# A change to a kernel

A Trainium2 kernel in raw Bass. Each change is traced through the code before it is run; then its result is given, and at the end why.

## The inputs

From the reference program:

~~~python
D_MODEL = 2048
BATCH = 1
SEQ = 256
DEPTH = 1
CHUNK = 64
PLE_DIM = 256
DN_HEADS = 16
DN_HEAD_DIM = 128
DN_WIDTH = DN_HEADS * DN_HEAD_DIM
SHORT_CONV = 4
CONV_CH = D_MODEL
CONV_KERNEL = 31
N_BRANCHES = 2
EPS = 1e-6
IN_SIZES = (3 * DN_WIDTH,
            DN_WIDTH,
            DN_HEADS,
            DN_HEADS,
            2 * CONV_CH,
            CONV_CH,
            N_BRANCHES * D_MODEL)
IN_COLS = sum(IN_SIZES)
N_HEADS = 16
QK_NOPE_DIM = 128
ROPE_DIM = 64
V_HEAD_DIM = 128
Q_LORA_RANK = 512
KV_LORA_RANK = 512
MLA_WIDTH = N_HEADS * V_HEAD_DIM
CONV_WIDTH = D_MODEL
CONV_K = 3
ROPE_THETA = 10000.0
RMS_EPS = 1e-6
BLOCK_Q = 128
IN_SPLIT = [
    Q_LORA_RANK,
    KV_LORA_RANK,
    ROPE_DIM,
    MLA_WIDTH,
    CONV_WIDTH,
    CONV_WIDTH,
    CONV_WIDTH,
    CONV_WIDTH,
    D_MODEL,
    D_MODEL,
]
IN_TOTAL = sum(IN_SPLIT)
_drawn_inputs = setup_inputs
def setup_inputs(seed=0):
    out = dict(first_inputs(seed))
    for name, value in second_inputs(seed + 1).items():
        if name != "x":
            out[name + "_2"] = value
    return out
def setup_inputs(seed=0):
    import zlib
    import numpy as np
    out = dict(_drawn_inputs(seed))
    spreads = {}
    factors = {'b_gate': 8.0,
     'b_dw': 2.892,
     'ln_b': 6.536,
     'pre_norm_g_2': 2.822,
     'q_a_norm_g_2': 8.0,
     'kv_a_norm_g_2': 8.0,
     'post_norm_g_2': 5.432}
    for name, (base, spread) in spreads.items():
        noise = np.random.default_rng([zlib.crc32(name.encode()), seed]).standard_normal(out[name].shape)
        drawn = base * np.exp(spread * noise) if base else spread * noise
        out[name] = __import__('jax').numpy.asarray(drawn.astype(out[name].dtype))
    for name, factor in factors.items():
        out[name] = (out[name] * factor).astype(out[name].dtype)
    return out
~~~

## The kernel

This version passes the check below. Parts that the changes do not touch are left out, as marked.

~~~python
from contextlib import ExitStack
import concourse.bass as bass
from concourse import mybir
ALU = mybir.AluOpType
ACT = mybir.ActivationFunctionType
AX = mybir.AxisListType
F32 = mybir.dt.float32
F32R = mybir.dt.float32r
I32 = mybir.dt.int32
P = 128
TOK = 256
TT = TOK // P
# ... lines 13 to 28 left out
SEQ_CHUNK = 64
# ... lines 30 to 33 left out
NCH = TOK // SEQ_CHUNK
SCAN = 2 * (NCH - 1)
CHUNK_ROWS = [slice(c * SEQ_CHUNK, (c + 1) * SEQ_CHUNK) for c in range(TOK // 2 // SEQ_CHUNK)]
# ... lines 37 to 141 left out
        self.eng, self.sem, self.n = eng, sem, 0
# ... lines 143 to 145 left out
    def wait(self, lag=0):
# ... lines 147 to 160 left out
def build_layer(nc, t, out):
# ... lines 162 to 164 left out
    def sem(name):
        if name not in sems:
            sems[name] = ctx.enter_context(nc.semaphore(name))
        return sems[name]
# ... lines 169 to 186 left out
    with ctx:
# ... lines 188 to 192 left out
        lvl = sb("lvl", [P, LEVELS, SEQ_CHUNK])
        m1u = sb("m1u", [P, SEQ_CHUNK])
        tri_c, ident_c = sb("tri_c", [P, SEQ_CHUNK]), sb("ident_c", [P, SEQ_CHUNK])
# ... lines 196 to 253 left out
        with ExitStack() as st:
# ... lines 255 to 271 left out
            decT, xs, bf, uinv, tinv = [s1(n, [P, TT, GH, SEQ_CHUNK]) for n in ("decT", "xs", "bf", "uinv", "tinv")]
            qkT = s1("qkT", [P, TT, GH, SEQ_CHUNK])
            state = s1("state", [P, GH, DK])
            oh, ol = s1("oh", [P, GH, TOK], F32R), s1("ol", [P, GH, TOK], F32R)
            gm, us, wT, otok, osq = xs, qd, kbT, qT, kT
# ... lines 277 to 324 left out
        X = ctx.enter_context(nc.psum_tensor("aux", [P, 4, NB], F32))
# ... lines 326 to 328 left out
        def used(ph, hl, i=0):
# ... lines 330 to 334 left out
        def _(sp):
# ... lines 336 to 345 left out
            def load_block(ph, bl, w, col, i=0, cl=None):
                cl = 4 * bl if cl is None else cl
                for c in range(KT // CHUNK_KT):
                    load(ph, cl + c, w[:, CHUNK_KT * c:CHUNK_KT * (c + 1), bass.ds(col, NB)], i)
# ... lines 350 to 396 left out
            with sp.Fori(0, NJ) as i:
# ... lines 398 to 402 left out
                for n, col in enumerate((C2_CG, C2_CIN, C2_ZC, C2_BG)):
                    load_block(ph, None, w_in2, i * NB + col, i, cl=4 + 4 * n)
# ... lines 405 to 419 left out
        def _(pool):
# ... lines 421 to 444 left out
            for m in (same, tri_incl, strict_lo):
                c.link(g.memset(m[:], 1.0))
                v = m[:].rearrange("p (b s) -> p b s", s=SEQ_CHUNK)
                c.link(g.affine_select(out=v, in_=v, compare_op=ALU.is_ge, fill=0.0, base=0,
                                       pattern=[[-SEQ_CHUNK, P // SEQ_CHUNK], [0, SEQ_CHUNK]], channel_multiplier=1))
                c.link(g.affine_select(out=v, in_=v, compare_op=ALU.is_ge, fill=0.0, base=SEQ_CHUNK - 1,
                                       pattern=[[SEQ_CHUNK, P // SEQ_CHUNK], [0, SEQ_CHUNK]], channel_multiplier=-1))
# ... lines 452 to 456 left out
            for n in range(2):
                c.link(g.memset(half_ones[n * SEQ_CHUNK:(n + 1) * SEQ_CHUNK, n, :], 1.0))
# ... lines 459 to 473 left out
            for rows_ in CHUNK_ROWS:
                c.inc(g.tensor_copy(lvl[rows_], lvl_wide[rows_, :, rows_]))
                c.inc(g.tensor_copy(m1u[rows_], m1u_wide[rows_, rows_]))
                c.inc(g.tensor_copy(tri_c[rows_], tri_incl[rows_, rows_]))
# ... lines 478 to 529 left out
            def delta_out(d):
                pool.wait_ge(sem("oT_lo"), 2 * (d + 1))
# ... lines 532 to 636 left out
        def _(act):
# ... lines 638 to 648 left out
            def sig(ins, name, value):
                ins.then_inc(sem(name), 1)
                act.wait_ge(sem(name), value)
# ... lines 652 to 838 left out
            def delta(hl, dv):
# ... lines 840 to 862 left out
                if hl == 16:
                    bank_copies(us, (0, 1), "uw_done", dv, "uw_ready", 4)
                    for n, r in enumerate(CHUNK_ROWS):
                        act.wait_ge(sem("uw_done"), dv(4, TT + n + 1))
                        sig(nc.scalar.copy(wT[:, :, :, r].rearrange("p t h i -> p (t h) i"), X[:, 2 + n].rearrange("p (m i) -> p m i", i=SEQ_CHUNK)),
# ... lines 868 to 888 left out
                if hl == 30:
                    act.wait_ge(sem("oT_tr"), dv(1, 1))
                    for q in range(2):
                        sig(A(oh[:, 2 * q:2 * q + 2], X[:, q].rearrange("p (a b) -> p a b", a=2), ACT.Copy, scale=pc2[:, R2_DN:R2_DN + 1]),
                            "oT_hi", dv(2, q + 1))
# ... lines 894 to 1153 left out
        def _(dve):
            c = Chain(dve, sem("dve_order"))
            V = nc.vector
            TC2 = TT * GH
            def sig(ins, name, value):
                ins.then_inc(sem(name), 1)
                dve.wait_ge(sem(name), value)
# ... lines 1161 to 1169 left out
            def over(ap, n):
                return ap.unsqueeze(2).to_broadcast([P, ap.shape[1], n])
            def rep(ap, n):
                return ap.unsqueeze(1).to_broadcast([P, n, ap.shape[1]])
            th = lambda tile: tile[:].rearrange("p t h d -> p (t h) d")
            col = lambda k: dcol[:, k].rearrange("p t h -> p (t h)")
            flat = lambda tile: tile[:].rearrange("p a b -> p (a b)")
            banks = lambda b: X[:, b:b + 2].rearrange("p b (h d) -> p (b h) d", h=GH)
            chunks = lambda b: X[:, b].rearrange("p (m d) -> p m d", d=SEQ_CHUNK)
# ... lines 1179 to 1248 left out
            def decays_in():
# ... lines 1250 to 1254 left out
                c.link(V.tensor_tensor(a_in, ba[:, :, HEADS:2 * HEADS], rep(ba_const[:, 1, :], TT), ALU.add))
# ... lines 1256 to 1259 left out
            def decays_log():
# ... lines 1261 to 1264 left out
                c.link(V.scalar_tensor_tensor(glog[:], ba_tmp[:, 5], -1.0, rep(ba_const[:, 0, :], TT), ALU.mult, ALU.mult))
# ... lines 1266 to 1322 left out
                    if hl == 4:
                        dve.wait_ge(sem("upad_ready"), i + 1)
                    if hl == 8:
                        gate_bias(0, ph, 0, i, i + 1)
                    if hl == 16:
                        gate_bias(1, ph, 1, i, i + 1)
                    conv_steps(steps, hl, 4, 31)
                c.wait()
                dve.sem_inc(sem("conv_done"), 1)
                glu(ph, 3, i, freed(ph, 2, i), i + 1)
                c.restart()
            ph = PH["GT3"]
            LAST = NJ - 1
            steps = [(k, a, LAST) for k in range(1, TAPS) for a in range(CT)]
            tap.apart = CT
            for hl in range(ph.hn):
                ahead(ph, hl)
                if hl == 0:
                    c.link(V.tensor_copy(pcw[:], pc[:, LAST * CT:, 0:TAPS + 1]))
                    rope_angles()
                if hl == 3:
                    rope_cosines()
                if hl == 4:
                    dve.wait_ge(sem("upad_ready"), NJ)
                if hl == 8:
                    gate_bias(0, ph, 0, 0, NJ)
                conv_steps(steps, hl, 4, 44)
            gate_bias(1, ph, 1, 0, NJ)
            ph = PH["ZB"]
            def z_gate(j):
                dve.wait_ge(sem("tanh_ready"), TANH_ZB + j + 1)
                gated(lambda x: sz0[:, x], lambda x: th0[:, x], j % 2, used(PH["ZB"], 8 * j + 7), freed(PH["ZB"], j))
            q4 = lambda tile, q: tile[:, CT * q:CT * (q + 1)]
            row4 = rep(rows[:], CT)
            def ln_centered(q):
                dve.wait_ge(sem("rows_ready"), 2)
                V.tensor_tensor(q4(y, q), q4(y, q), row4, ALU.subtract).then_inc(sem("ln_centered"), 1)
            def ln_norm(q):
                dve.wait_ge(sem("rows_ready"), 3)
                dve.wait_ge(sem("ln_centered"), NJ)
                V.tensor_tensor(q4(y, q), q4(y, q), row4, ALU.mult).then_inc(sem("ln_norm"), 1)
            for hl in range(ph.hn):
                ahead(ph, hl)
                if at_block(hl, 1) is not None:
                    z_gate(at_block(hl, 1))
                conv_steps(steps, 16 + hl, 4, 44)
                if 16 + hl == 44:
                    c.wait()
                    dve.sem_inc(sem("conv_done"), 1)
                if hl == LN_MEAN + 2:
                    ln_centered(0)
            c.restart()
            ph = PH["QKVZ"]
            def own(ph, hl, i, tap0=0):
                if hl == 0:
                    for n in range(3):
                        c.link(V.tensor_copy(wq4[:, n], pc[:, bass.ds(i * GH, GH), R_SC + n:N_ROWS:3]))
                    if tap0:
                        dve.sem_inc(sem("once_ready"), 1)
                for n, (_, _, _, (conv, conv_end), silu, back) in enumerate(OWN):
                    if hl == conv:
                        dve.wait_ge(sem("cpad_ready"), i * 3 + (n + 1))
                        if tap0:
                            dve.wait_ge(sem("tap0_ready"), n + 1)
                    if conv <= hl <= conv_end:
                        steps, m = [(k, h) for k in range(tap0, SHORT) for h in range(GH)], conv_end - conv + 1
                        for k, h in steps[len(steps) * (hl - conv) // m:len(steps) * (hl - conv + 1) // m]:
                            c.wait(GH - 1)
                            win, w = cpad[:, h, k:k + TOK], wq4[:, n, h, k:k + 1]
                            if k == 0:
                                c.inc(V.tensor_scalar(cy[:, h], win, w, None, ALU.mult))
                            else:
                                c.inc(V.scalar_tensor_tensor(cy[:, h], win, w, cy[:, h], ALU.mult, ALU.add))
                    if hl == conv_end:
                        c.wait()
                        dve.sem_inc(sem("conv4_done"), 1)
                    if hl == silu and n < 2:
                        dve.wait_ge(sem("cth_ready"), i * 3 + (n + 1))
                        sig(V.scalar_tensor_tensor(flat(cth), flat(cth), 1.0, flat(cy), ALU.add, ALU.mult), "s_ready", i * 2 + (n + 1))
                    if hl == back + 2 and n < 2:
# ... lines 1403 to 1418 stand in the diff
                if hl == 8:
                    c.inc(V.tensor_tensor(th(kbe), th(ktok), over(col(4), DK), ALU.mult))
                if hl == 10:
                    sig(V.tensor_tensor(th(ke), th(ktok), over(col(5), DK), ALU.mult), "k_scaled", dv(1, 1))
                    c.wait()
                if hl == 1:
                    dve.wait_ge(sem("kbT_tr"), dv(1, 1))
                    sig(V.tensor_copy(th(kbT), banks(2)), "kbT_ready", dv(1, 1))
                if hl == 3:
                    dve.wait_ge(sem("B_done"), dv(1, 1))
                    dve.wait_ge(sem("decT_ready"), dv(1, 1))
                    sig(V.tensor_tensor(th(bf), chunks(2), th(decT), ALU.mult), "bf_ready", dv(1, 1))
                    c.inc(V.tensor_tensor(th(decT), th(decT), rep(tri_c[:], TC2), ALU.mult))
                    c.link(V.tensor_tensor(th(xs), th(bf), rep(m1u[:], TC2), ALU.mult))
                    sig(V.tensor_tensor(th(uinv), rep(ident_c[:], TC2), th(xs), ALU.subtract), "uinv_ready", dv(1, 1))
                if hl == 4:
                    dve.wait_ge(sem("qdT_tr"), dv(1, 1))
                    sig(V.tensor_copy(th(qdT), banks(2)), "qdT_ready", dv(1, 1))
                if hl == 5:
                    dve.wait_ge(sem("qk_done"), dv(1, 1))
                    sig(V.tensor_tensor(th(qkT), chunks(0), th(decT), ALU.mult), "qkT_ready", dv(1, 1))
                def v_silu(x):
                    dve.wait_ge(sem("cth_ready"), dv(3, 3))
                    at = slice(x * P, (x + 1) * P)
                    v = flat(cth).rearrange("p (h n) -> p h n", h=GH)[:, :, at]
                    sig(V.scalar_tensor_tensor(v, v, 1.0, cy[:, :, at], ALU.add, ALU.mult), "v_ready", dv(2, x + 1))
                for l in range(LEVELS):
                    if hl == 6 + 2 * l:
                        dve.wait_ge(sem("lx_done"), dv(LEVELS, l + 1))
                        sig(V.tensor_tensor(th(xs), chunks(0), rep(lvl[:, l, :], TC2), ALU.mult), "xs_ready", dv(LEVELS, l + 1))
                    if hl == 7 + 2 * l:
                        dve.wait_ge(sem("ly_done"), dv(LEVELS, l + 1))
                        s = 4 << l
                        late = lambda ap: ap.rearrange("p m (b s) -> p (m b) s", s=s)[:, :, s // 2:]
                        early = lambda ap: ap.rearrange("p m (b s) -> p (m b) s", s=s)[:, :, 0:s // 2]
                        ins = V.tensor_tensor(late(th(uinv)), late(th(uinv)), late(chunks(0)), ALU.subtract)
                        if l < LEVELS - 1:
                            c.inc(ins)
                            ins = V.tensor_tensor(early(th(tinv)), early(th(tinv)), early(chunks(2)), ALU.subtract)
                        sig(ins, "inv_ready", dv(LEVELS, l + 1))
                        c.wait()
                if hl in (6, 7):
                    v_silu(hl - 6)
                for n in range(NCH):
                    x, (rows, out_rows) = n // 2, scan_rows(n)
                    if hl == 17 + 2 * n and n:
                        dve.wait_ge(sem("scan_done"), dv(SCAN, 2 * n))
                        for h in (0, GH // 2):
                            v = us[rows, x, h:h + GH // 2].rearrange("p h d -> p (h d)")
                            ins = V.tensor_tensor(v, v, X[out_rows[h], 0, h * DK:(h + GH // 2) * DK], ALU.subtract)
                            if h == 0:
                                c.inc(ins)
                        sig(ins, "scan_ready", dv(SCAN, 2 * n))
                        c.wait()
                    if hl == 18 + 2 * n and n < NCH - 1:
                        dve.wait_ge(sem("scan_done"), dv(SCAN, 2 * n + 1))
                        if n == 0:
                            sig(V.tensor_copy(state[:].rearrange("p h d -> p (h d)"), X[:, 0]), "scan_ready", dv(SCAN, 1))
                        else:
                            for h in range(GH):
                                ins = V.scalar_tensor_tensor(state[:, h], state[:, h], degl[:, x, n % 2, h:h + 1],
                                                             X[:, 0, h * DK:(h + 1) * DK], ALU.mult, ALU.add)
                                if h < GH - 1:
                                    c.inc(ins)
                            sig(ins, "scan_ready", dv(SCAN, 2 * n + 1))
                            c.wait()
                if hl == 25:
                    dve.wait_ge(sem("o_sq"), dv(2, 1))
                    sig(V.tensor_reduce(col(11), th(osq), AX.X, ALU.add), "o_square", dv(1, 1))
                if hl == 28:
                    dve.wait_ge(sem("o_sq"), dv(2, 2))
                    sig(V.tensor_tensor(th(otok), th(otok), th(sz), ALU.mult), "o_gated", dv(1, 1))
                if hl == 31:
                    for q in range(2):
                        dve.wait_ge(sem("oT_hi"), dv(2, q + 1))
                        sig(V.scalar_tensor_tensor(ol[:, 2 * q:2 * q + 2], X[:, q].rearrange("p (a b) -> p a b", a=2), pc2[:, R2_DN:R2_DN + 1],
                                                   oh[:, 2 * q:2 * q + 2].bitcast(F32), ALU.mult, ALU.subtract), "oT_lo", dv(2, q + 1))
            dve.wait_ge(sem("gate_out"), 32 * NJ)
            dve.wait_ge(sem("mask_ready"), MASK_LVL)
            c.link(V.memset(cpad[:, :, 0:SHORT - 1], 0.0))
# ... lines 1499 to 1574 left out
            def mix_gain(j):
                js = slice(j * NB, (j + 1) * NB)
                dve.wait_ge(acc_free[j % 2], freed(PH["MIX"], j))
                c.link(V.tensor_tensor(mix[:, :, js], mix[:, :, js], rep(gpost[:, js], TT), ALU.mult))
# ... lines 1579 to 1621 left out
            def ple_gain(j):
                js = slice(j * NB, (j + 1) * NB)
                c.link(V.tensor_tensor(gained(j), e[:, :, js], rep(gple[:, js], TT), ALU.mult))
# ... lines 1625 to 1709 left out
            for i in range(ph.iters):
                for hl in range(ph.hn):
# ... lines 1712 to 1722 left out
                    if hl == 5:
                        dve.wait_ge(acc_free[1], freed(ph, 1, i))
                        for x in range(TT):
                            q = qst[:, x].rearrange("p (h d) -> p h d", h=GH)
                            rope(q[:, :, NOPE:NOPE + ROPE // 2], q[:, :, NOPE + ROPE // 2:], qr[:, x], rep(cos_t[:, x], GH), rep(sin_t[:, x], GH),
# ... lines 1728 to 1732 left out
                    if hl == 12:
                        dve.wait_ge(sem("sc_done"), i + 1)
                        c.link(V.tensor_tensor(sc[:], X[:, 0:GH, 0:SCORES], rep(amask[:], GH), ALU.add))
# ... lines 1736 to 1743 left out
                    if hl == 19:
                        dve.wait_ge(sem("pv_done"), i + 1)
                        dve.wait_ge(sem("ost_free"), i + 1)
                        sig(V.tensor_tensor(th(ost), banks(0), over(rec[:].rearrange("p t h -> p (t h)"), VD), ALU.mult), "ost_ready", i + 1)
# ... lines 1748 to 1813 left out
            def out_gain(j):
                js = slice(j * NB, (j + 1) * NB)
                dve.wait_ge(acc_free[j % 2], freed(PH["OUT"], j))
                c.link(V.tensor_tensor(outst[:, :, js], outst[:, :, js], rep(gpost2[:, js], TT), ALU.mult))
# ... lines 1818 to 1836 left out
        def _(pe):
# ... lines 1838 to 1911 left out
                channels_first(cols(u), 0).then_inc(sem("uT_tr"), 1)
            x_transposed(0)
            x_transposed(1)
            ph = PH["GLU0"]
            for hl in range(ph.hn):
                pe.wait_ge(sem("op_lo"), 2 * OP_HT + hl + 1)
                model_half(ph, hl, 0, r1)
                if hl + 2 < KT // 2:
                    x_transposed(hl + 2)
            narrow(PH["BA"], r1, 2 * HEADS, 3)
            ph = PH["GLU1"]
            for hl in range(ph.hn):
                model_half(ph, hl, 0, r1)
                if hl == 0:
                    pe.wait_ge(sem("prep_ready"), PREP_NARROW)
                    narrow_tr(narrow_t, 2 * HEADS, 3).then_inc(sem("rows_tr"), 1)
                if hl == 1:
                    rows_transposed()
                if hl == 4:
                    log_decays()
            ph = PH["GLU"]
            with pe.Fori(0, ph.iters) as i:
                for hl in range(ph.hn):
                    model_half(ph, hl, i, r1)
                    if hl == 2:
                        u_transposed(ph, i)
            ph = PH["GT3"]
            for hl in range(ph.hn):
                model_half(ph, hl, 0, r1)
                if hl == 2:
                    u_transposed(ph, 0)
            ph = PH["ZB"]
            def part_sums(tile, kt):
                r = CHUNK_ROWS[kt % 2]
                return T.matmul(X[r, 0, 0:TOK], ones_mean[:, 0:SEQ_CHUNK], tile, start=kt < 2, stop=kt >= KT - 2)
            def z_transposed(j):
                pe.wait_ge(acc_free[j % 2], freed(PH["ZB"], j))
                channels_first(cols(sz0), 2).then_inc(sem("zT_tr"), 1)
            for hl in range(ph.hn):
                model_half(ph, hl, 0, r1)
                if at_block(hl, 2) is not None:
                    z_transposed(at_block(hl, 2))
                if hl == LN_MEAN:
                    pe.wait_ge(sem("conv_done"), NJ + 1)
                    for kt in range(KT):
                        ins = part_sums(y[:, kt], kt)
                    ins.then_inc(sem("small_done"), 1)
                if hl == LN_MEAN + 1:
                    pe.wait_ge(sem("rows_ready"), 1)
                    T.matmul(X[:, 1, 0:TOK], ones_mean[:], rows[:], start=True, stop=True).then_inc(sem("small_done"), 1)
            ph = PH["QKVZ"]
            def own(ph, hl, i):
                for n, (_, to_channels, _, _, _, back) in enumerate(OWN):
                    if hl == to_channels:
                        pe.wait_ge(acc_free[n % 2], freed(ph, n, i))
                        if n == 1:
                            pe.wait_ge(sem("tok_ready"), i * 2 + 1)
                        channels_first(cols(praw), OWN_BANKS[n]).then_inc(sem("ch_tr"), 1)
                    if hl == back and n < 2:
                        pe.wait_ge(sem("s_ready"), i * 2 + (n + 1))
                        pf = cth[:].rearrange("p a b -> p (a b)")
                        for x in range(TT):
                            for h in range(GH):
                                ins = T.transpose(X[:, 2 + x, h * DK:(h + 1) * DK], pf[:, h * TOK + x * P:h * TOK + (x + 1) * P], ident[:])
                        ins.then_inc(sem("tok_tr"), 1)
            PAIRS = [(x, h) for x in range(TT) for h in range(GH)]
            def per_chunk(bank, lhsT, rhs):
                for m, (x, h) in enumerate(PAIRS):
                    for r in CHUNK_ROWS:
                        ins = T.matmul(X[r, bank, m * SEQ_CHUNK:(m + 1) * SEQ_CHUNK], lhsT(x, h, r), rhs(x, h, r), start=True, stop=True)
                return ins
            def rows_of(tile):
                return lambda x, h, r: tile[r, x, h]
            def columns_of(tile):
                return lambda x, h, r: tile[:, x, h, r]
            def per_head_tr(bank, src, name=None):
                for x, h in PAIRS:
                    ins = T.transpose(X[:, bank + x, h * P:(h + 1) * P], src[:, x, h], ident[:])
                    if name is not None and h == GH - 1:
                        ins.then_inc(sem(name), 1)
# ... lines 1992 to 1997 stand in the diff
                    per_head_tr(2, kb).then_inc(sem("kbT_tr"), 1)
                if hl == 1:
                    pe.wait_ge(sem("kT_ready"), dv(2, 2))
                    pe.wait_ge(sem("gm_ready"), dv(1, 1))
                    T.matmul(X[:, 0], strict_lo[:], gm[:].rearrange("p t h i -> p (t h i)"), start=True, stop=True).then_inc(sem("decay_done"), 1)
                if hl == 2:
                    pe.wait_ge(sem("kbT_ready"), dv(1, 1))
                    per_chunk(2, columns_of(kT), columns_of(kbT)).then_inc(sem("B_done"), 1)
                if hl == 3:
                    pe.wait_ge(sem("decT_ready"), dv(1, 1))
                    pe.wait_ge(sem("q_scaled"), dv(1, 1))
                    per_head_tr(0, qtok, "qT_tr")
                    pe.wait_ge(sem("bf_ready"), dv(1, 1))
                    per_head_tr(2, qd).then_inc(sem("qdT_tr"), 1)
                if hl == 4:
                    pe.wait_ge(sem("qT_ready"), dv(2, 2))
                    per_chunk(0, columns_of(kT), columns_of(qT)).then_inc(sem("qk_done"), 1)
                    pe.wait_ge(sem("uinv_ready"), dv(1, 1))
                    pe.wait_ge(sem("qdT_ready"), dv(1, 1))
                    per_chunk(2, rows_of(uinv), lambda x, h, r: ident[r, r]).then_inc(sem("tinv_tr"), 1)
                for l in range(LEVELS):
                    if hl == 5 + 2 * l:
                        if l == 0:
                            pe.wait_ge(sem("qkT_ready"), dv(1, 1))
                            pe.wait_ge(sem("tinv_ready"), dv(1, 1))
                        else:
                            pe.wait_ge(sem("inv_ready"), dv(LEVELS, l))
                        per_chunk(0, rows_of(bf), rows_of(tinv)).then_inc(sem("lx_done"), 1)
                    if hl == 6 + 2 * l:
                        pe.wait_ge(sem("xs_ready"), dv(LEVELS, l + 1))
                        ins = per_chunk(0, rows_of(xs), rows_of(uinv))
                        if l < LEVELS - 1:
                            if hl == 10 and i is not None:
                                pe.wait_ge(sem("cpad_ready"), i * 3 + 1)
                            ins = per_chunk(2, rows_of(uinv), rows_of(xs))
                        ins.then_inc(sem("ly_done"), 1)
                if hl in (7, 9):
                    x = (hl - 7) // 2
                    pe.wait_ge(sem("v_ready"), dv(2, x + 1))
                    if x:
                        pe.wait_ge(sem("vb_ready"), dv(2, x))
                    for h in range(GH):
                        at = h * TOK + x * P
                        ins = T.transpose(X[:, 1, h * DK:(h + 1) * DK], cth[:].rearrange("p a b -> p (a b)")[:, at:at + P], ident[:])
                    ins.then_inc(sem("v_tr"), 1)
                if hl == 15:
                    pe.wait_ge(sem("vb_ready"), dv(2, 2))
                    pe.wait_ge(sem("inv_ready"), dv(LEVELS, LEVELS))
                    pe.wait_ge(sem("k_scaled"), dv(1, 1))
                    for x, h in PAIRS:
                        for r in CHUNK_ROWS:
                            ins = T.matmul(X[r, x, h * P:(h + 1) * P], uinv[r, x, h], vb[r, x, h], start=True, stop=True)
                        if h == GH - 1:
                            ins.then_inc(sem("uw_done"), 1)
                    for m, (x, h) in enumerate(PAIRS):
                        for n, r in enumerate(CHUNK_ROWS):
                            ins = T.matmul(X[:, 2 + n, m * SEQ_CHUNK:(m + 1) * SEQ_CHUNK], kbe[r, x, h], uinv[r, x, h], start=True, stop=True)
                            if (x, h) == PAIRS[-1]:
                                ins.then_inc(sem("uw_done"), 1)
                for n in range(NCH):
                    x, (rows, out_rows) = n // 2, scan_rows(n)
                    hs = [slice(h * DK, (h + 1) * DK) for h in range(GH)]
                    if hl == 16 + 2 * n and n:
                        pe.wait_ge(sem("scan_ready"), dv(SCAN, 2 * n - 1))
                        for h in TURNS:
                            ins = T.matmul(X[out_rows[h], 0, hs[h]], wT[:, x, h, rows], state[:, h], start=True, stop=True)
                        ins.then_inc(sem("scan_done"), 1)
                    if hl == 17 + 2 * n:
                        if n == 0:
                            pe.wait_ge(sem("uw_ready"), dv(4, 4))
                        else:
                            pe.wait_ge(sem("scan_ready"), dv(SCAN, 2 * n))
                            pe.wait_ge(sem("o_ready"), dv(NCH, n))
                            for h in TURNS:
                                T.matmul(X[out_rows[h], 1, hs[h]], qdT[:, x, h, rows], state[:, h], start=h % (GH // 2) == 0, stop=False)
                        for h in TURNS:
                            ins = T.matmul(X[out_rows[h], 1, hs[h]], qkT[rows, x, h], us[rows, x, h],
                                           start=n == 0 and h % (GH // 2) == 0, stop=(h + 1) % (GH // 2) == 0)
                        ins.then_inc(sem("o_done"), 1)
                        if n < NCH - 1:
# ... lines 2078 to 2082 left out
                    channels_first(lambda x, a: otok[:, x, a], 0).then_inc(sem("oT_tr"), 1)
# ... lines 2084 to 2321 left out
~~~

## The check

Each version is built for the chip and then run in the instruction-level simulator with its race detector on. The run must end, and the outputs must be finite and agree with the reference within bounds. A version can fail by a data race, a semaphore race, a deadlock, NaN or inf, wrong values, a read of memory that it has not written, or a refusal by the build. The simulator fills memory that was never written with NaN and refuses most reads of bytes that still belong to an earlier tile. The race detector takes semaphore waits and drains, with what follows from them, as order. Queue order serves between TensorE's matmuls and transposes, except in the row-tile case below; on another engine it does not order a compute instruction's write after an earlier compute instruction's read, whatever the distance. It also counts as data races, when nothing orders them, two engines on one PSUM bank and 32-partition quadrant, reads included; two matmuls from different row tiles of one tiling mode into one bank and quadrant; and two Pool instructions in which different Q7 cores both read or both write the same 16 partitions, the cores being counted from each operand's start partition. A wait on an engine's compute instruction covers its earlier compute instructions. Most reads of SBUF or PSUM bytes last written under another tensor's name are refused, padding included.

## Change 1, to the kernel above

~~~diff
--- before.py
+++ after.py
@@ -1403,16 +1403,15 @@
                         dve.wait_ge(sem("qk_sq"), i * 2 + (n + 1))
                         sig(V.tensor_reduce(col(8 + n), cy[:].rearrange("p a n -> p (a n)").rearrange("p (m d) -> p m d", d=DK), AX.X, ALU.add),
                             "qk_square", i * 2 + (n + 1))
-                if hl == 31:
+                if hl == 30:
                     dve.wait_ge(sem("cols_ready"), i + 1)
                     sig(V.tensor_tensor(th(ktok), th(ktok), over(col(2), DK), ALU.mult), "ktok_ready", i + 1)
                     sig(V.tensor_tensor(th(kb), th(ktok), over(col(3), DK), ALU.mult), "kb_ready", i + 1)
+                    sig(V.tensor_tensor(th(gm), rep(tri_c[:], TC2), over(col(7), SEQ_CHUNK), ALU.mult), "gm_ready", i + 1)
             def z_silu(ph, i):
                 dve.wait_ge(sem("tanh_ready"), i + (TANH_Z + 1))
                 gated(lambda x: sz[:, x].rearrange("p h d -> p (h d)"), lambda x: sz[:, x].rearrange("p h d -> p (h d)"), 1, used(ph, 31, i), freed(ph, 3, i))
             def delta(hl, dv):
-                if hl == 0:
-                    sig(V.tensor_tensor(th(gm), rep(tri_c[:], TC2), over(col(7), SEQ_CHUNK), ALU.mult), "gm_ready", dv(1, 1))
                 if hl == 2:
                     c.link(V.tensor_tensor(th(qtok), th(qtok), over(col(0), DK), ALU.mult))
                     sig(V.tensor_tensor(th(qd), th(qtok), over(col(1), DK), ALU.mult), "q_scaled", dv(1, 1))
@@ -1992,6 +1991,9 @@
                 return ins
             def delta(hl, dv, i=None):
                 if hl == 0:
+                    if dv(2, 0):
+                        pe.wait_ge(sem("oT_hi"), dv(2, 0))
+                        pe.wait_ge(sem("oT_lo"), dv(2, 0))
                     pe.wait_ge(sem("ktok_ready"), dv(1, 1))
                     per_head_tr(0, ktok, "kT_tr")
                     pe.wait_ge(sem("kb_ready"), dv(1, 1))
~~~

### Trace

1. The diff by hunk:
   - `own` on VectorE: the `cols_ready` block moves from hl 31 to hl 30. It multiplies `ktok` in place and writes `kb`.
   - Same block: it gains the `gm` write, with `gm_ready` at `i + 1`. `gm` is `xs`; the write reads `tri_c` and `col(7)`.
   - VectorE `delta`: the hl 0 `gm` write goes.
   - PE `delta` hl 0: waits on `oT_hi` and `oT_lo` at `dv(2, 0)`, under `if dv(2, 0):`, before writing X banks 0 to 3.

2. Is the `gm_ready` count unchanged? PE hl 1 waits `gm_ready >= dv(1, 1)`. The neighbouring `ktok_ready` is signalled with `i + 1` and waited for with `dv(1, 1)`, so for delta 0, 1 and 3 the values are 1, 2 and 4 on both sides. `gm_ready` now has that pairing, with one increment per block. The count closes.

3. Does the earlier `gm` write land on live `xs`? `gm, us, wT, otok, osq = xs, qd, kbT, qT, kT` shows that only `gm` shares `xs`. The delta that runs beside `own` writes `xs` at hl 6+2l, and PE reads it in `per_chunk(0, rows_of(xs), ...)` and `per_chunk(2, rows_of(uinv), rows_of(xs))`. VectorE waits `ly_done >= dv(LEVELS, l + 1)` at hl 7+2l. `s = 4 << l` over a 64-row chunk suggests five levels, so the last such wait is at hl 15. PE hl 15 reads `uinv`, `vb` and `kbe`; the scan uses `us`, `wT`, `state`, `qkT` and `qdT`. At hl 30 `xs` has no remaining printed reader.

4. Is `gm` kept until its reader is done? PE reads it at the next hl 1 and increments `decay_done`. VectorE next writes `xs` at hl 3, after `decT_ready` and `B_done`. `B_done` is incremented by a PE instruction later than the decay matmul, and a wait on it covers that matmul. It closes.

5. Are the operands of `gm` ready? `col(7)` was formerly read at delta hl 0 with no wait beyond the earlier `cols_ready`; the new read follows the same `cols_ready >= i + 1`. `tri_c` is made by Pool in the loop that makes `lvl`; VectorE waits `mask_ready >= MASK_LVL` before this phase's loops. `MASK_LVL`'s value is left out, and so is Pool's production of the columns. On trip 0, `gate_out` at `32 * NJ` also precedes the write.

6. Do `ktok` and `kb` one step earlier overwrite anything? The running delta reads `ktok` last at hl 8 and 10. PE read `kb` at hl 0, and `kbT_tr` was waited for at hl 1. Neither has a printed use between hl 30 and 31.

7. What did the old place protect? At hl 31 VectorE reads `X[:, q]`, banks 0 and 1, for `oT_lo`; PE hl 0 then writes those banks through `per_head_tr(0, ktok, "kT_tr")`. With `ktok_ready` issued at hl 30 it no longer follows those reads. The Trainium skill's PSUM page makes a PE write against an engine's read of one bank and quadrant a collision. The new waits ask 2d of each: for d = 1 it is 2, for d = 3 it is 6. The signals reach `dv(2, q + 1)`, that is 2 after delta 0 and 6 after delta 2. Both ACT's and VectorE's reads are therefore ordered.

8. Banks 2 and 3: `kb_ready` still follows `ktok_ready` on VectorE, and `own`'s transposes there are read before `tok_ready` and `cpad_ready`. The `OWN` hl numbers are left out.

9. Can VectorE at hl 30 block itself? `cols_ready` comes from Pool. ACT's printed hl 30 work waits `oT_tr`, which depends on `o_gated`, signalled by VectorE at hl 28. If Pool made the columns only after an event VectorE signals at hl 31, such as a `conv4_done` there, the two would stop; those lines are left out. `oT_lo` at 31 needs only `oT_hi`. PE's added wait stands at the following hl 0, after VectorE's hl 31, so it adds no cycle.

10. `if dv(2, 0):` is zero for a literal first delta, where nothing precedes. In a runtime loop it may be an expression; its truth value rests on the library. If taken, a wait for 0 passes.

11. Weighing: the riskiest new access is PE's write of banks 0 and 1 after the early `ktok_ready`, and `pe.wait_ge(sem("oT_lo"), dv(2, 0))` closes it. The residue is a hidden dependence on Pool and the truth test. The forecast is a pass.

Verdict before the run: it passes the check (chance of passing: 77 in 100).

### Result

The version passed the check. It also gave the right result on a Trainium2 chip.

## Why change 1 passed

A near version failed with a data race:

~~~text
PsumBankConflict: PSUM bank conflict (core 0): PE WRITE(aux) and the earlier Activation READ(aux) both use PSUM bank 4, partitions 0-31, and nothing orders them: the earlier instruction is Activation instruction #449 and engine PE is only synchronized with Activation instructions through #448.
Prior Instruction I-2660 : ACT Activation wait:S[oT_tr]>=R[Activation_Activation___fori_2334_i_snap_2337] out=[dt.float32r@oh_set:[[1024, 128], [1, 512]]] in=[dt.float32@aux_set:[[2048, 128], [1, 512]], 0, dt.float32@pc2_set+8:[[9, 128], [1, 1]], 0] func=ActivationFunctionType.Copy  update:S[oT_hi]++1
[cut]
~~~

From that version to this one:

~~~diff
--- before.py
+++ after.py
@@ -1992,4 +1992,7 @@
             def delta(hl, dv, i=None):
                 if hl == 0:
+                    if dv(2, 0):
+                        pe.wait_ge(sem("oT_hi"), dv(2, 0))
+                        pe.wait_ge(sem("oT_lo"), dv(2, 0))
                     pe.wait_ge(sem("ktok_ready"), dv(1, 1))
                     per_head_tr(0, ktok, "kT_tr")
~~~

The risky place is PE's `per_head_tr(0, ktok, "kT_tr")` at `hl == 0`, which writes X banks 0 and 1. The previous delta's last readers of those banks are ACT at `hl == 30`, writing `oh` from `X[:, q]`, and VectorE at `hl == 31`, writing `ol`.

PE waited only for `ktok_ready`. While that was signalled at `hl == 31`, it likely came behind the `oT_lo` instructions on VectorE, so it carried both readers; the call order of `delta` and `own` is not printed. Signalled at `hl == 30`, it no longer carries them.

The near version shows this. Its message names a PE write and an Activation read of `aux` in PSUM bank 4, partitions 0-31. The read waits on `oT_tr`, updates `oT_hi` and has no bank offset, so it is likely the `q = 0` copy out of `X[:, 0]`. PE was ordered only through Activation #448, and the read is #449.

The two versions differ only in the waits for `oT_hi` and `oT_lo` at `dv(2, 0)`. That target equals the prior delta's final count, `dv(2, q + 1)` with `q = 1`. The PSUM page gives the rule: two engines may not use one bank and quadrant at once, reads included.

The moved `gm` write is safe too: in the printed lines, the last `xs` readers are finished by VectorE's `ly_done` wait at `hl == 15`.

The trace in hindsight. The forecast was right. Step 7 decided it: it found the lost order on banks 0 and 1 and the waits that restore it, 2 for the delta after delta 0 and 6 for the delta after delta 2. 

Step 3's five levels are inferred from `s = 4 << l`. Steps 5, 8 and 9 rest partly on left-out lines: `MASK_LVL`, the `OWN` table and Pool's column work. Step 10 left open how `if dv(2, 0):` behaves in a runtime loop. The pass, set against the near failure, shows the guarded waits do take effect where they are needed, and it settles step 9's doubt about a stop at `hl == 30`.

To carry over. When a signal is moved earlier on its engine, list the reads it used to follow, on that engine and on others it had waited for. Check that whoever waits for it before reusing a PSUM bank has another wait covering each of those reads.
